# A change to a kernel

A Trainium2 kernel in raw Bass. Each change is traced through the code before it is run; then its result is given, and at the end why.

## The inputs

From the reference program:

~~~python
D_MODEL = 1024
BATCH = 1
SEQ = 256
DEPTH = 2
N_BRANCH = 4
HEAD_DIM = 64
BRANCH_WIDTH = D_MODEL // N_BRANCH
N_HEADS = BRANCH_WIDTH // HEAD_DIM
NORM_EPS = 1e-6
RW_DECAY_LORA = 64
RW_AAA_LORA = 64
RW_GATE_LORA = 128
RW_DECAY_SCALE = 0.606531
RW_LN_EPS = 64e-5
SB_BLOCK = 128
RET_CHUNK = 128
RET_GN_EPS = 1e-5
ROPE_BASE = 10000.0
CONV_WIDTH = 31
CONV_LN_EPS = 1e-5
D_FF = 2816
N_EXPERTS = 8
TOP_K = 2
D_FF_EXPERT = 1408
MOE_BLOCK = 256
RW_IN = 3 * BRANCH_WIDTH + RW_DECAY_LORA + RW_AAA_LORA + RW_GATE_LORA
SB_IN = 3 * BRANCH_WIDTH
RET_IN = 4 * BRANCH_WIDTH
CONV_IN = 2 * BRANCH_WIDTH
N_IN = RW_IN + SB_IN + RET_IN + CONV_IN
MIX_SPLITS = [RW_IN, RW_IN + SB_IN, RW_IN + SB_IN + RET_IN]
RW_SPLITS = [BRANCH_WIDTH, 2 * BRANCH_WIDTH, 3 * BRANCH_WIDTH,
             3 * BRANCH_WIDTH + RW_DECAY_LORA, 3 * BRANCH_WIDTH + RW_DECAY_LORA + RW_AAA_LORA]
DEPTH_2 = 1
N_HEADS_2 = 8
N_KV_GROUPS = 2
GROUP_SIZE = N_HEADS_2 // N_KV_GROUPS
CMP_STRIDE = 16
def setup_inputs(seed=0):
    out = dict(first_inputs(seed))
    for name, value in second_inputs(seed + 1).items():
        if name != "x":
            out[name + "_2"] = value
    return out
def setup_inputs(seed=0):
    import zlib
    import numpy as np
    out = dict(_drawn_inputs(seed))
    spreads = {}
    factors = {'rw_w2': 3.013,
     'rw_k_k': 15.136,
     'rw_ln_b': 8.0,
     'sb_q_norm': 3.072,
     'sb_k_norm': 2.737,
     'conv_b': 7.087,
     'conv_ln_b': 8.0,
     'q_norm_gain_2': 8.0,
     'k_norm_gain_2': 8.0,
     'cmp_b1_2': 8.0,
     'lru_ba_2': 64.0,
     'lru_bx_2': 45.236,
     'rel_bias_2': 5.845}
    for name, (base, spread) in spreads.items():
        noise = np.random.default_rng([zlib.crc32(name.encode()), seed]).standard_normal(out[name].shape)
        drawn = base * np.exp(spread * noise) if base else spread * noise
        out[name] = __import__('jax').numpy.asarray(drawn.astype(out[name].dtype))
    for name, factor in factors.items():
        out[name] = (out[name] * factor).astype(out[name].dtype)
    return out
~~~

## The kernel

This version passes the check below. Parts that the changes do not touch are left out, as marked.

~~~python
import concourse.bass as bass
import numpy as np
from concourse import mybir
F32 = mybir.dt.float32
U32 = mybir.dt.uint32
I32 = mybir.dt.int32
F32R = mybir.dt.float32r
ALU = mybir.AluOpType
ACT = mybir.ActivationFunctionType
AX = mybir.AxisListType
P = 128
T = 256
# ... lines 13 to 18 left out
HD = 64
CH = 32
NCH = T // CH
# ... lines 22 to 25 left out
TAPS = 31
PAD = TAPS - 1
# ... lines 28 to 38 left out
SEC_AT = MOE_AT + EXPERTS * EXP_BLOCKS
# ... lines 40 to 45 left out
PCOL = {}
_at = 0
for _name, _n in [("norm_mix", 8), ("norm_ffn", 8), ("mu", 8), ("w0", 2), ("a0", 2), ("k_k", 2), ("k_a", 2),
                  ("r_k", 2), ("rw_ln_w", 2), ("rw_ln_b", 2), ("sb_q", 1), ("sb_k", 1), ("ret_gn", 2),
                  ("dw", 2 * TAPS), ("conv_b", 2), ("conv_ln_w", 2), ("conv_ln_b", 2), ("is_moe", 1),
# ... lines 51 to 55 left out
QCOL = {}
# ... lines 57 to 72 left out
def constants():
# ... lines 74 to 101 left out
    before = (same & (i[:, None] < i[None, :])).astype(np.float32)
    upto = (same & (i[:, None] <= i[None, :])).astype(np.float32)
    put("grams", np.stack([-before, upto, before, upto], 1))
    put("negstrict", -before.T)
    put("resets", np.tile((np.arange(T) % CH != 0).astype(np.float32), (P, 1)))
    put("eps", np.tile(np.array([NORM_EPS, NORM_EPS * HD, RW_LN_EPS, GN_EPS, 1.0, 0, 0, 0], np.float32), (P, 1)))
    put("iota", np.tile(np.arange(CAP, dtype=np.float32), (P, 1)))
    put("iota8", np.tile(np.arange(8, dtype=np.float32), (P, 1)))
    return c
SPARE_AT = 28704
PARAMS2_AT = 29120
class Plan:
    def __init__(self, nc, known):
        self.sem = {e: nc.alloc_semaphore(f"{e}_steps") for e in ("pe", "act", "dve", "pool", "sp")}
        self.count = dict.fromkeys(self.sem, 0)
        self.known = known
        self.steps = {}
        self.section = None
    def done(self, engine, name=None, by=1):
        self.count[engine] += by
        if name:
            assert (self.section, name) not in self.steps, name
            self.steps[self.section, name] = (engine, self.count[engine])
        return self.sem[engine], by
    def after(self, name, section=None):
        engine, n = self.known[section or self.section, name] if self.known is not None else ("pe", 1)
        return self.sem[engine], n
def program(nc, dram, known):
    plan = Plan(nc, known)
    after, done = plan.after, plan.done
# ... lines 132 to 149 left out
    banks = {n: nc.alloc_psum_tensor(f"bank_{n}", [P, 512], F32)[:, :] for n in ("P0", "P1", "Z0", "Z1", "O", "C", "Y", "X")}
# ... lines 151 to 153 left out
    C = lambda name, i=0, n=None: col(cst, CCOL, name, i, n)
# ... lines 155 to 188 left out
def carver(env):
    at = [0]
    def cut(*dims):
        n = int(np.prod(dims))
        a = env["arena"][:, at[0]:at[0] + n]
        at[0] += n
        assert at[0] <= env["arena"].shape[1], at[0]
        if len(dims) == 2:
            a = a.rearrange("p (a b) -> p a b", a=dims[0])
        elif len(dims) == 3:
            a = a.rearrange("p (a b c) -> p a b c", a=dims[0], b=dims[1])
        elif len(dims) == 4:
            a = a.rearrange("p (a b c d) -> p a b c d", a=dims[0], b=dims[1], c=dims[2])
        elif len(dims) == 5:
            a = a.rearrange("p (a b c d e) -> p a b c d e", a=dims[0], b=dims[1], c=dims[2], d=dims[3])
        return a
    cut.at = at
    return cut
def rounded(env, cut, name, a, n):
    start = -(-cut.at[0] // 8) * 8
    cut.at[0] = start + a * n
    assert cut.at[0] <= env["arena"].shape[1]
# ... lines 211 to 216 left out
def load_blocks(env, sp, first, last):
    for n in range(first, last):
# ... lines 219 to 221 left out
class Blocks:
    def __init__(self, env, pe, first, slots=None):
        self.env, self.pe, self.first, self.n, self.unreleased, self.splits = env, pe, first, 0, 0, 0
        self.slots = slots or env["w_hi"]
    def next(self):
        slot, r = (self.first + self.n) % RING, (self.first + self.n) // RING
# ... lines 228 to 232 left out
    def split(self, k=KD):
        slot, part = (self.first + self.n) % RING, self.splits % len(self.slots)
# ... lines 235 to 246 left out
class HiParts:
    def __init__(self, env, a, first, blocks, section=None, slots=None):
        self.slots = slots or env["w_hi"]
        self.env, self.a, self.first, self.blocks, self.n = env, a, first, blocks, 0
        self.done = env["sem"]("blocks_hi_parts_written", section)
    def upto(self, count):
        env, a = self.env, self.a
        for i in range(self.n, min(count, len(self.blocks))):
            n = self.first + self.blocks[i]
            slot = n % RING
            a.wait_ge(env["blk_in"][slot], (n // RING + 1) * 16)
            if i >= len(self.slots):
                a.wait_ge(env["blk_used"], self.first + self.blocks[i - len(self.slots)] + 1)
            elif self.first:
                a.wait_ge(env["blk_used"], self.first)
# ... lines 262 to 264 left out
class LoParts:
    def __init__(self, env, v, first, blocks, section=None, slots=None):
        self.slots = slots or env["w_hi"]
        self.env, self.v, self.first, self.blocks, self.n = env, v, first, blocks, 0
        self.hi_done = env["sem"]("blocks_hi_parts_written", section)
        self.done = env["sem"]("blocks_lo_parts_written", section)
    def upto(self, count):
        env, v = self.env, self.v
        for i in range(self.n, min(count, len(self.blocks))):
            slot = (self.first + self.blocks[i]) % RING
# ... lines 275 to 280 left out
def load_section(env):
    nc, dram, x, ring, banks = env["nc"], env["dram"], env["x"], env["ring"], env["banks"]
    after, done, ident, C = env["after"], env["done"], env["ident"], env["C"]
    cut = carver(env)
    cut.at[0] = SPARE_AT
# ... lines 286 to 308 left out
def mix_section(env, layer):
    nc, dram, x, banks, h_hi, h_lo = (env[n] for n in ("nc", "dram", "x", "banks", "h_hi", "h_lo"))
    after, done, C, eps, ident, col, plan = (env[n] for n in ("after", "done", "C", "eps", "ident", "col", "plan"))
    first = MIX1_AT if layer else 0
    P0, P1, Z0, Z1, BO, BC, BY, BX = (banks[n] for n in ("P0", "P1", "Z0", "Z1", "O", "C", "Y", "X"))
    pair = lambda b: b.rearrange("p (j t) -> p j t", j=2)
    quad = lambda b: b.rearrange("p (j t) -> p j t", j=4)
    cut = carver(env)
    prm = env["params"][:, layer]
    R = lambda name, i=0, n=1: col(prm, PCOL, name, i, n)
# ... lines 319 to 321 left out
    KR = cut(2, NCH, 2, P)
    BK = cut(2, 2, NCH, P)
    Vst = cut(NCH, HD)
    region_at = cut.at[0]
# ... lines 326 to 329 left out
    region_end = cut.at[0]
    yst, ysq = (M[:, i].rearrange("p a n -> p (a n)").rearrange("p (c v) -> p c v", c=NCH) for i in range(2))
    yT = MT[:, 0].rearrange("p a n -> p (a n)").rearrange("p (j t) -> p j t", j=2)
    cut.at[0] = region_at
# ... lines 334 to 336 left out
    assert cut.at[0] <= region_end + 512, (cut.at[0], region_end)
    cut.at[0] = max(cut.at[0], region_end)
    pv = praw.rearrange("p a b -> p (a b)")
    kp, kn, prev, sbn = (pv[:, i * 512:(i + 1) * 512].rearrange("p (j t) -> p j t", j=2) for i in range(4))
    vv, gg, bonus, sbq, sbk, sbo = (cut(2, T) for _ in range(6))
    values = cut(2, TT2, T)
    sbv, rv = values[:, 0], values[:, 1]
    rg, acc, scr = (cut(2, T) for _ in range(3))
    u = cut(2, PAD + T)
    az = cut(384)
    dec = cut(2, NCH)
    w0h, small = cut(4), cut(64)
    assert cut.at[0] <= SPARE_AT, cut.at[0]
    uflat, rflat = u.rearrange("p j t -> p (j t)"), rv.rearrange("p a t -> p (a t)")
    A1 = sbo.rearrange("p j t -> p (j t)").rearrange("p (i n) -> p i n", i=4)
    exz = vv.rearrange("p j t -> p (j t)")[:, 0:384]
    at_ = uflat[:, 0:384]
    S = rflat[:, 0:256].rearrange("p (a j n) -> p a j n", a=2, j=2)
    Se = rflat[:, 256:384].rearrange("p (j n) -> p j n", j=2)
    rhsn, sa = rflat[:, 384:448], rflat[:, 448:512]
    mview = merged.rearrange("p k t -> p (k t)")
    rq, rkk, rqr, rkr = (mview[:, i * 512:(i + 1) * 512].rearrange("p (j t) -> p j t", j=2) for i in range(4))
# ... lines 359 to 361 left out
    def sync(sp):
# ... lines 363 to 365 left out
        load_blocks(env, sp, first if layer else 3, first + MIX_BLOCKS)
    def gpsimd(g):
        if layer:
            g.wait_ge(*after("h2_lo_3", "mix0"))
        g.memset(praw[:, :, 0:1], 0.0).then_inc(*done("pool", "praw_zeroed"))
        if layer == 0:
# ... lines 372 to 377 stand in the diff
            hi, lo = blocks.split()
            for k in range(KD):
                if blocks.n == 1 and k % 2 == 0:
                    pe.wait_ge(*after(f"h_lo_{k // 2}"))
                mm = three_passes(pe, bank[:, j * T:(j + 1) * T], hi[:, k, :], lo[:, k, :], h_hi[:, k, :], h_lo[:, k, :],
                                  k == 0, k == KD - 1)
# ... lines 384 to 387 left out
        def project_values():
            for b in range(4):
                hi, lo = blocks.split(2)
                for i in range(2):
                    k = 2 * b + i
                    for a in range(TT2):
                        s = slice(a * P, (a + 1) * P)
# ... lines 395 to 401 left out
        for k in range(KD):
# ... lines 403 to 406 left out
            mm = pe.matmul(BX[:, 0:T], C("ones"), sqx[:, k, :], start=(k == 0), stop=(k == KD - 1))
# ... lines 408 to 436 left out
        take(BX, "kk_norm")
# ... lines 438 to 440 left out
        pe.matmul(BX, C("headones"), flat(scr), start=True, stop=True).then_inc(*done("pe", "kk_ss"))
# ... lines 442 to 461 left out
        take(BX, "sbq_rms")
        pe.wait_ge(*after("sbq_sq"))
        pe.matmul(BX, C("headones"), flat(sbo), start=True, stop=True).then_inc(*done("pe", "sbq_ss"))
        in_proj("conv_a")
        take(BX, "sbk_rms")
        pe.wait_ge(*after("sbk_sq"))
        pe.matmul(BX, C("headones"), flat(sbo), start=True, stop=True).then_inc(*done("pe", "sbk_ss"))
# ... lines 469 to 496 left out
                        if c == 0:
                            blocks.release(mm)
                mm.then_inc(*done("pe", f"p_{branch}_{q}"))
            blocks.unreleased += 2
        def gram(c):
            z = Z0 if c % 2 == 0 else Z1
            take(z, f"gram_{c}")
            for w in range(2):
                for j in range(2):
                    mm = pe.matmul(z[:, w * T:(w + 1) * T], BK[:, w, j, c, :],
                                   KR[:, j, c].rearrange("p w n -> p (w n)"), start=(j == 0), stop=(j == 1))
            mm.then_inc(*done("pe", f"p_gram_{c}"))
            if c % 4 == 0:
                take(BX, f"A_{c // 4}")
            for j in range(2):
                mm = pe.matmul(quad(BX)[:, c % 4, :], KR[:, j, c, 0, :], BK[:, 0, j, c, :], start=(j == 0), stop=(j == 1))
            if c % 4 == 3:
                mm.then_inc(*done("pe", f"p_A_{c // 4}"))
            o = BO if c % 2 == 0 else BC
            take(o, f"BK_{c}")
            for w in range(2):
                for j in range(2):
                    mm = pe.transpose(quad(o)[:, 2 * w + j, :], BK[:, w, j, c, :], ident)
            mm.then_inc(*done("pe", f"p_BK_{c}"))
        pe.wait_ge(*after("expanded"))
        for c in range(NCH):
# ... lines 523 to 526 left out
        def squares(g, k):
# ... lines 528 to 533 left out
            for i in range(4):
                mm = pe.matmul(quad(BC)[:, i, :], mt[i], m[i], start=True, stop=True)
            mm.then_inc(*done("pe", f"p_M_{g}_{k}"))
            if k < 4:
                take(BX, f"MT_{g}_{k}")
                for i in range(4):
                    mm = pe.matmul(quad(BX)[:, i, :], m[i], mt[i], start=True, stop=True)
                mm.then_inc(*done("pe", f"p_MT_{g}_{k}"))
        def inverse(g, k):
# ... lines 543 to 545 left out
            for i in range(4):
                mm = pe.matmul(quad(BY)[:, i, :], M[:, k % 2, i, :], TI[:, 4 * g + i, :], start=True, stop=True)
            mm.then_inc(*done("pe", f"p_TI_{g}_{k}"))
        def ret_scores(hh):
            z = Z0 if hh % 2 == 0 else Z1
            b, j = (hh % 2) * HD, hh // 2
            take(z, f"ret_s_{hh}")
# ... lines 553 to 555 left out
        def attend(hh, values, weights, ready, out_name):
            b, j = (hh % 2) * HD, hh // 2
            pe.wait_ge(*after(ready))
            pe.matmul(BO[b:b + HD, j * T:(j + 1) * T], values[:, 0, hh * HD:(hh + 1) * HD], weights[:, 0:T],
                      start=True, stop=False, skip_group_check=True)
            pe.matmul(BO[b:b + HD, j * T + P:(j + 1) * T], values[:, 1, hh * HD:(hh + 1) * HD], weights[:, T:T + P],
                      start=False, stop=True, skip_group_check=True).then_inc(*done("pe", out_name))
        pe.wait_ge(*after("rot_k"))
        ret_scores(0)
        squares(0, 1)
        gate(8)
        take(BO, "ret_o")
        for k in range(1, 5):
            inverse(0, k)
            if k < 4:
                squares(0, k + 1)
            attend(k - 1, rv, az if k % 2 else at_, f"ret_s_{k - 1}", f"p_ret_o_{k - 1}")
            if k < 4:
                ret_scores(k)
            gate(8 + k)
        squares(1, 1)
        gate(13)
        take(Z0, "ret_xc")
        pe.wait_ge(*after("ret_o"))
        pe.matmul(Z0, C("headones"), flat(rq), start=True, stop=True).then_inc(*done("pe", "ret_sum"))
        inverse(1, 1)
# ... lines 582 to 591 left out
        for j in range(2):
            mm = pe.matmul(Z0[:, 0:T], C("ones"), acc[:, j, :], start=(j == 0), stop=(j == 1))
# ... lines 594 to 603 left out
        apply("conv", acc, "conv_out")
# ... lines 605 to 612 left out
        def sb_cum(hh):
            z = Z0 if hh % 2 == 0 else Z1
            take(z, f"sb_a_{hh}")
            pe.matmul(z[:, 0:T], C("negtri"), az[:, 0:T], start=False, stop=False, skip_group_check=True)
            pe.matmul(z[:, T:T + P], C("negtri"), az[:, T:T + P], start=False, stop=False, skip_group_check=True)
            pe.matmul(z[:, P:T], C("negones"), az[:, T:T + P], start=False, stop=False, skip_group_check=True)
# ... lines 619 to 621 left out
        def scan_rhs(c):
            take(BC, f"rhs_{c}")
            if c:
                pe.wait_ge(*after(f"S_{c}"))
                for j in range(2):
                    pe.matmul(BC[:, 0:HD], KR[:, j, c, 0, :], S[:, c % 2, j, :], start=(j == 0), stop=False)
# ... lines 628 to 632 left out
        def scan_state(c):
            pe.wait_ge(*after(f"sa_{c}"))
            if c < NCH - 1:
                take(BC, f"S_{c + 1}")
                for j in range(2):
                    o = BC[:, (2 + j) * HD:(3 + j) * HD]
                    pe.matmul(o, BK[:, 0, j, c, :], sa, start=True, stop=False)
                    mm = pe.matmul(o, BK[:, 1, j, c, :], Vst[:, c, :], start=False, stop=True)
                mm.then_inc(*done("pe", f"p_S_{c + 1}"))
            y = BY[:, c * HD:(c + 1) * HD]
            if c:
                for j in range(2):
                    pe.matmul(y, KR[:, j, c, 1, :], S[:, c % 2, j, :], start=(j == 0), stop=False)
# ... lines 646 to 673 left out
        for c in range(NCH):
# ... lines 675 to 684 left out
            if c % 2 == 1:
                attend(hh, sbv, at_, f"sb_a_{hh}", f"sb_o_{hh}")
# ... lines 687 to 723 left out
    def scalar(a):
# ... lines 725 to 729 left out
        hi = HiParts(env, a, first, MIX_SPLIT)
# ... lines 731 to 738 left out
        act(az[:, 0:T], BX[:, 0:T], ACT.Sqrt, "x_rms", scale=1.0 / D, bias=eps("norm"))
# ... lines 740 to 767 left out
        act(kn, pair(BX), ACT.Sqrt, "kk_norm")
# ... lines 769 to 785 left out
        act(acc, rg, ACT.Tanh, "rg_th", scale=0.5)
        a.wait_ge(*after("sbq_ss"))
        act(sbn, pair(BX), ACT.Sqrt, "sbq_rms", bias=eps("sbq"))
# ... lines 789 to 791 left out
        act(u[:, :, PAD:PAD + T], pair(P1), ACT.Copy, "conv_a")
        a.wait_ge(*after("sbk_ss"))
        a.wait_ge(*after("sbq_n"))
        act(sbn, pair(BX), ACT.Sqrt, "sbk_rms", scale=1.0 / HD, bias=eps("norm"))
# ... lines 796 to 798 left out
        act(acc, pair(P0), ACT.Tanh, "conv_b", scale=0.5)
# ... lines 800 to 806 left out
        for c in range(NCH):
            hi.upto(28 + c)
            a.wait_ge(*after(f"p_BK_{c}"))
            act(BK[:, :, :, c, :], quad((BO, BC)[c % 2]).rearrange("p (w j) n -> p w j n", w=2), ACT.Copy, f"BK_{c}")
# ... lines 811 to 813 left out
        def m_copy(g, k):
            a.wait_ge(*after(f"p_M_{g}_{k}"))
            act(M[:, k % 2], quad(BC), ACT.Copy, f"M_{g}_{k}")
# ... lines 817 to 842 left out
        act(scr, acc, ACT.Square, "conv_sq")
        m_copy(1, 4)
        a.wait_ge(*after("conv_ss"))
        act(at_[:, 0:T], Z1[:, 0:T], ACT.Sqrt, "conv_std", scale=1.0 / T, bias=eps("gn"))
        a.wait_ge(*after("conv_lin"))
        act(scr, acc, ACT.Tanh, "conv_th", scale=0.5)
        for c in range(NCH):
            hh = c // 2
            if c % 2 == 0:
                hi.upto(44 + 12 * c // 8)
                a.wait_ge(*after(f"sb_z_{hh}"))
                act(exz, (Z0, Z1)[hh % 2][:, 0:384], ACT.Abs)
                act(exz, exz, ACT.Exp, scale=-1.0)
                act(exz, exz, ACT.Ln, f"sb_ln_{hh}", bias=eps("one"))
            if c % 2 == 1:
# ... lines 858 to 861 left out
                act(at_, (Z0, Z1)[hh % 2][:, 0:384], ACT.Exp, f"sb_a_{hh}")
# ... lines 863 to 888 left out
        act(az[:, 0:T], Z0[:, 0:T], ACT.Sqrt, "x2_rms", scale=1.0 / D, bias=eps("norm"))
        h_part("h2_hi", "h2")
    def vector(v):
# ... lines 892 to 895 left out
        ts = lambda out, a0, s1, s2, op0, op1=None, name=None: link(
            v.tensor_scalar(out, a0, s1, s2, op0) if op1 is None else v.tensor_scalar(out, a0, s1, s2, op0, op1), name)
        stt = lambda out, a0, s, a1, op0, op1, name=None: link(
            v.scalar_tensor_tensor(out=out, in0=a0, scalar=s, in1=a1, op0=op0, op1=op1), name)
        MUL, ADD, SUB, MAX = ALU.mult, ALU.add, ALU.subtract, ALU.max
        lo = LoParts(env, v, first, MIX_SPLIT)
        def h_part(name, hi_name, q):
            v.wait_ge(*after(f"{hi_name}_{q}"))
            k = slice(2 * q, 2 * q + 2)
            tt(h_lo[:, k, :], merged[:, k, :], h_hi[:, k, :].bitcast(F32), SUB, f"{name}_{q}")
        def normed(gain, name):
            link(v.reciprocal(az[:, 0:T], az[:, 0:T]))
            for k in range(KD):
                stt(merged[:, k, :], x[:, k, :], R(gain, k), az[:, 0:T], MUL, MUL, f"{name}_{k // 2}" if k % 2 else None)
# ... lines 910 to 916 left out
        ts(w0h, R("w0", 0, 4), 0.5, None, MUL, name="w0h")
        v.wait_ge(*after("praw_zeroed"))
        for q in range(4):
# ... lines 920 to 922 left out
            for j in range(2):
                out = vv[:, j, :] if q == 2 else pm[:, 2 * q + j - (2 if q == 3 else 0), :]
                stt(out, scr[:, j, :], R("mu", 2 * q + j), praw[:, 2 * q + j, 1:T + 1], MUL, ADD,
                    "v" if q == 2 and j else None)
        for j in range(2):
            ts(kk[:, j, :], pm[:, 2 + j, :], R("k_k", j), None, MUL, name="kkr" if j else None)
        lo.upto(12)
        v.wait_ge(*after("lora_g_th"))
        ts(pm[:, 5, :], pm[:, 5, :], 0.5, 0.5, MUL, ADD, name="lora_g_in")
        v.wait_ge(*after("thw"))
        ts(sig, sig, 0.5, 0.5, MUL, ADD)
# ... lines 934 to 939 left out
        ts(av, av, 0.5, 0.5, MUL, ADD)
        for j in range(2):
            ts(kp[:, j, :], av[:, j, :], 1.0, R("k_a", j), SUB, MUL)
        stt(kp, kp, 1.0, pm[:, 2:4, :], ADD, MUL)
        v.wait_ge(*after("kk_norm"))
        for j in range(2):
            stt(scr[:, j, :], pm[:, j, :], R("r_k", j), kp[:, j, :], MUL, MUL, "rkr" if j else None)
        lo.upto(14)
        ts(kn, kn, 1e-12, None, MAX)
# ... lines 949 to 956 left out
        for hh in range(4):
            lo.upto(18 + hh)
            j, b, c0 = hh // 2, (hh % 2) * HD, hh * CH
            tt(KR[b:b + HD, j, :, 0, c0:c0 + CH], chunks(kk, j, b), chunks(eM, j, b), MUL)
            tt(KR[b:b + HD, j, :, 1, c0:c0 + CH], chunks(pm, j, b), chunks(eP, j, b), MUL)
            tt(BK[b:b + HD, 0, j, :, c0:c0 + CH], chunks(kk, j, b), chunks(av, j, b), MUL)
            tt(BK[b:b + HD, 1, j, :, c0:c0 + CH], chunks(kp, j, b), chunks(eN, j, b), MUL,
# ... lines 964 to 975 left out
        ts(acc, acc, 0.5, 0.5, MUL, ADD)
        tt(rg, rg, acc, MUL, "rg_silu")
        v.wait_ge(*after("sbq_rms"))
        link(v.reciprocal(sbn, sbn))
        stt(sbq, sbq, R("sb_q"), sbn, MUL, MUL, "sbq_n")
# ... lines 981 to 983 left out
        stt(sbk, sbk, R("sb_k"), sbn, MUL, MUL, "sbk_n")
        cos, sin = (C(n).unsqueeze(1).broadcast_to([P, 2, T]) for n in ("cos", "sin"))
        for raw, out, bank, swap, name in ((rq, rqr, BO, "swap_q", "rot_q"), (rkk, rkr, BC, "swap_k", "rot_k")):
            tt(out, raw, cos, MUL)
            v.wait_ge(*after(swap))
            tt(scr, pair(bank), sin, MUL, name)
# ... lines 990 to 1004 stand in the diff
            tt(G[:, c], quad((Z0, Z1)[c % 2]), C("grams").rearrange("p (a n) -> p a n", a=4), MUL, f"gram_{c}")
            if c % 4 == 3:
                g = c // 4
                v.wait_ge(*after(f"p_A_{g}"))
# ... lines 1009 to 1015 stand in the diff
        def mt_copy(g, k):
            v.wait_ge(*after(f"p_MT_{g}_{k}"))
            link(v.tensor_copy(MT[:, k % 2], quad(BX)), f"MT_{g}_{k}")
        def inverse_add(g, k):
            v.wait_ge(*after(f"p_TI_{g}_{k}"))
            t = TI[:, 4 * g:4 * g + 4, :]
            tt(t, t, quad(BY), ADD, f"TI_{g}_{k}")
        def ret_s(hh):
            z, out = (Z0, Z1)[hh % 2], (az, at_)[hh % 2]
            v.wait_ge(*after(f"p_ret_s_{hh}"))
            if hh >= 2:
                v.wait_ge(*after(f"p_ret_o_{hh - 2}"))
            d = C("decay", hh * T, T)
            tt(out[:, 0:T], z[:, 0:T], d, MUL)
            tt(out[:, T:T + P], z[:, T:T + P], d[:, 0:P], MUL, f"ret_s_{hh}")
        def apply(branch, slot, banks2, pairs=range(4)):
            for q in pairs:
                v.wait_ge(*after(f"p_{branch}_{q}"))
                bank = pair(banks2[q % 2])
                last = branch == "rw"
                gt = gates[:, slot, 2 * q:2 * q + 2, :]
                out = merged[:, 2 * q:2 * q + 2, :]
                if branch == "ret":
                    stt(out, gt, 1.0, bank, ADD, MUL, f"applied_{branch}_{q}")
                else:
                    stt(scr, gt, 1.0, bank, ADD, MUL, f"applied_{branch}_{q}")
                    tt(out, out, scr, ADD, f"merged_{q}" if last else None)
                    if last and q:
                        h_part("m_lo", "m_hi", q - 1)
            if last:
# ... lines 1046 to 1050 left out
        mt_copy(0, 1)
        lo.upto(37)
        for k in range(1, 5):
            inverse_add(0, k)
            lo.upto(37 + k)
            if k < 3:
# ... lines 1057 to 1062 stand in the diff
        lo.upto(42)
        v.wait_ge(*after("ret_sum"))
        stt(rkk, pair(Z0), -1.0 / HD, rq, MUL, ADD, "ret_xc")
        inverse_add(1, 1)
        mt_copy(1, 2)
        lo.upto(43)
        v.wait_ge(*after("ret_std"))
        link(v.reciprocal(rq, rq))
        for j in range(2):
            stt(rkk[:, j, :], rkk[:, j, :], R("ret_gn", j), rq[:, j, :], MUL, MUL)
# ... lines 1073 to 1077 left out
        for j in range(2):
            stt(acc[:, j, :], Z0[:, 0:T], -1.0 / T, acc[:, j, :], MUL, ADD, "conv_xc" if j else None)
        inverse_add(1, 3)
        v.wait_ge(*after("conv_std"))
        link(v.reciprocal(at_[:, 0:T], at_[:, 0:T]))
        for j in range(2):
            stt(acc[:, j, :], acc[:, j, :], R("conv_ln_w", j), at_[:, 0:T], MUL, MUL)
        for j in range(2):
            ts(acc[:, j, :], acc[:, j, :], R("conv_ln_b", j), None, ADD, name="conv_lin" if j else None)
# ... lines 1087 to 1089 left out
        ts(scr, scr, 0.5, 0.5, MUL, ADD)
        tt(acc, acc, scr, MUL, "conv_out")
        apply("ret", 1, (P1, P0), range(2, 4))
        apply("conv", 0, (P1, P0))
        for c in range(NCH):
            hh = c // 2
            v.wait_ge(*after(f"p_rhs_{c}"))
            ts(rhsn, BC[:, 0:HD], -1.0, None, MUL, name=f"rhs_{c}")
            if c and c < NCH - 1:
                for j in range(2):
                    ts(Se[:, j, :], S[:, c % 2, j, :], dec[:, j, c:c + 1], None, MUL)
# ... lines 1101 to 1106 left out
            if c % 2 == 0:
                v.wait_ge(*after(f"sb_ln_{hh}"))
                stt(az, z, 0.0, exz, MAX, ADD, f"sb_sp_{hh}_raw")
                for o in (0, T):
                    tt(az[:, o:o + P], az[:, o:o + P], C("strictT"), MUL, f"sb_sp_{hh}" if o else None)
            lo.upto(44 + (12 * c + 12) // 8)
            if c < NCH - 1:
                v.wait_ge(*after(f"p_S_{c + 1}"))
                for j in range(2):
                    o = BC[:, (2 + j) * HD:(3 + j) * HD]
                    d = dec[:, j, c:c + 1]
                    if c == 0:
                        ts(S[:, 1, j, :], o, d, None, MUL, name="S_1" if j else None)
                    else:
                        stt(S[:, (c + 1) % 2, j, :], o, d, Se[:, j, :], MUL, ADD, f"S_{c + 1}" if j else None)
# ... lines 1122 to 1125 left out
        ts(small[:, 0:8], small[:, 0:8], 1.0 / HD, None, MUL)
# ... lines 1127 to 1139 left out
        for j in range(2):
            ts(yT[:, j, :], yT[:, j, :], R("rw_ln_w", j), R("rw_ln_b", j), MUL, ADD)
# ... lines 1142 to 1146 left out
        if layer:
            tt(env["router_gain"], R("router", 0, 64).rearrange("p (k e) -> p k e", k=KD),
               R("norm_ffn", 0, 8).unsqueeze(2).broadcast_to([P, KD, EXPERTS]), MUL, "router_gain")
        for q in range(4):
# ... lines 1151 to 1153 left out
            stt(xs, pair((P1, P0)[q % 2]), 0.5, xs, MUL, ADD, f"x_{q}")
# ... lines 1155 to 1171 left out
def gathered_sections(env):
    x, wt, parts, banks, rg, rt = (env[n] for n in ("x", "wt", "parts", "banks", "router_gain", "token_rms"))
    after, done, C, eps, ident, col, plan = (env[n] for n in ("after", "done", "C", "eps", "ident", "col", "plan"))
    P0, P1, Z0, Z1, BO, BC, BY, BX = (banks[n] for n in ("P0", "P1", "Z0", "Z1", "O", "C", "Y", "X"))
# ... lines 1176 to 1180 left out
    cut = carver(env)
# ... lines 1182 to 1191 left out
    env["overflow_at"] = cut.at[0]
# ... lines 1193 to 1199 left out
    assert cut.at[0] <= PARAMS2_AT, cut.at[0]
    squares = ysb[:, 0:512]
    cut.at[0] = PARAMS2_AT
# ... lines 1203 to 1205 left out
    tm_bank = lambda a, half: (BO, BC, BY, BX)[2 * a + half]
    gather_banks = (P0, P1, Z0, Z1, BO, BC, BY, BX)
# ... lines 1208 to 1217 left out
    def routing_gpsimd(g):
        g.wait_ge(*after("x_3", "mix1"))
        for k in range(KD):
            g.tensor_scalar(xg[:, k, :], x[:, k, :], gain(k), None, ALU.mult).then_inc(*done("pool", f"xg_{k}"))
# ... lines 1222 to 1278 left out
    def routing_vector(v):
# ... lines 1280 to 1283 left out
        ts = lambda out, a0, s1, s2, op0, op1=None, name=None: link(
            v.tensor_scalar(out, a0, s1, s2, op0) if op1 is None else v.tensor_scalar(out, a0, s1, s2, op0, op1), name)
        stt = lambda out, a0, s, a1, op0, op1, name=None: link(
            v.scalar_tensor_tensor(out=out, in0=a0, scalar=s, in1=a1, op0=op0, op1=op1), name)
        MUL, ADD, SUB, MAX = ALU.mult, ALU.add, ALU.subtract, ALU.max
# ... lines 1289 to 1294 left out
        for logits, m, iu, oh in ((lg, m1, i1u, oh1), (lg2, m2, i2u, oh2)):
            second = oh is oh2
            if second:
                stt(lg2, oh1, NEG, lg, MUL, ADD)
# ... lines 1299 to 1312 left out
        def low_parts(half):
            for t in range(TT2):
                v.wait_ge(*after(f"htm_hi_{half}_{t}"))
                c = slice(half * 512, (half + 1) * 512)
                stt(htm[1][:, t, c], tm_bank(t, half), rt[:, t:t + 1], htm[0][:, t, c].bitcast(F32), MUL, SUB, f"htm_lo_{half}_{t}")
        low_parts(0)
        v.wait_ge(*after("ranks"))
        stt(rank, Z0[:, 0:16].rearrange("p (a e) -> p a e", a=2), 1.0, chosen, ADD, MUL)
        ts(rank, rank, 1.0, None, SUB)
        link(v.tensor_reduce(most[:, 0:1], Z0[:, 16:24], AX.X, MAX))
        ts(most[:, 1:2], most[:, 0:1], CAP + 0.5, float(EXPERTS), ALU.is_gt, MUL)
# ... lines 1324 to 1330 left out
        ts(g12[:, 0, :], dm, 1.0, None, ADD)
# ... lines 1332 to 1336 left out
        stt(wt, rank, CAP - 0.5, w8, ALU.is_gt, MUL, "weights")
    def sync(sp):
        load_blocks(env, sp, MOE_AT + RING, SEC_AT + RING)
    def tensor(pe):
# ... lines 1341 to 1351 left out
        def group(e, g, first, last):
            bank, rows = group_banks[g % 2], 8 // group_blocks(g)
            for b in range(first, last):
# ... lines 1355 to 1362 left out
            if last == group_blocks(g):
# ... lines 1364 to 1370 left out
        def down(e, f):
            hi, lo = blocks.split(2)
            pe.wait_ge(*after(f"hidT_lo_{e}_{f // 2}"))
            for half, bank in enumerate((BY, BX)):
# ... lines 1375 to 1426 left out
    def scalar(a):
# ... lines 1428 to 1437 left out
        for e in range(EXPERTS):
# ... lines 1439 to 1452 left out
            for half, bank in enumerate((BY, BX)):
# ... lines 1454 to 1457 left out
    def vector(v):
# ... lines 1459 to 1462 left out
        ts = lambda out, a0, s1, s2, op0, op1=None, name=None: link(
            v.tensor_scalar(out, a0, s1, s2, op0) if op1 is None else v.tensor_scalar(out, a0, s1, s2, op0, op1), name)
        stt = lambda out, a0, s, a1, op0, op1, name=None: link(
            v.scalar_tensor_tensor(out=out, in0=a0, scalar=s, in1=a1, op0=op0, op1=op1), name)
        MUL, ADD, SUB, MAX = ALU.mult, ALU.add, ALU.subtract, ALU.max
# ... lines 1468 to 1509 left out
def dense_section(env):
    x, banks, h_hi, h_lo = (env[n] for n in ("x", "banks", "h_hi", "h_lo"))
    after, done, ident, plan = (env[n] for n in ("after", "done", "ident", "plan"))
# ... lines 1513 to 1515 left out
    cut = carver(env)
    cut.at[0] = SPARE_AT
# ... lines 1518 to 1521 left out
    def tensor(pe):
# ... lines 1523 to 1538 left out
        def down(f):
            hi, lo = blocks.split()
            pe.wait_ge(*after(f"hid_lo_{f}"))
            last = f == tiles - 1
            for d in range(KD):
                mm = three_passes(pe, out_banks[d // 2][:, (d % 2) * T:(d % 2 + 1) * T], hi[:, d, :], lo[:, d, :],
                                  hid_hi[:, f % 3, :], hid_lo[:, f % 3, :], f == 0 and d % 2 == 0, last and d % 2 == 1)
                if d == 0:
                    blocks.release(mm)
                if last and d % 2:
                    mm.then_inc(*done("pe", f"out_{d // 2}"))
            if not last:
# ... lines 1551 to 1566 left out
    def vector(v):
        lo = env["dense_lo_parts"]
        lo.upto(2)
        for f in range(tiles):
            lo.upto(3 * f + 3)
            v.wait_ge(*after(f"silu_{f}"))
            v.tensor_tensor(hid, sl[:, f % 3, :], hid_banks[f % 3][:, T:2 * T], ALU.mult).then_inc(*done("dve", f"hid_{f}"))
# ... lines 1574 to 1581 left out
        for q in range(4):
            v.wait_ge(*after(f"out_{q}"))
            xs = x[:, 2 * q:2 * q + 2, :]
            v.tensor_tensor(xs, xs, out_banks[q].rearrange("p (j t) -> p j t", j=2), ALU.add).then_inc(*done("dve", f"x_{q}"))
    return dict(sync=sync, tensor=tensor, scalar=scalar, vector=vector)
def overflow_section(env):
# ... lines 1588 to 1591 left out
    up_banks, Z0, Z1 = (banks["P0"], banks["P1"]), banks["Z0"], banks["Z1"]
# ... lines 1593 to 1597 left out
    cut = carver(env)
    h = cut(KD, T)
    cut.at[0] = env["overflow_at"]
# ... lines 1601 to 1655 left out
    def vector(v):
# ... lines 1657 to 1661 left out
        with v.Fori(0, EXPERTS) as e:
            v.tensor_tensor(we, wt[:, :, e], rt, ALU.mult).then_inc(weight_copied, 1)
            v.wait_ge(weight_copied, v.snap(e + 1))
            for g in range(GROUPS):
                v.wait_ge(gated, v.snap(e * (2 * GROUPS) + (2 * g + 2)))
                for t in range(TT2):
                    ins = v.scalar_tensor_tensor(out=hid[:, t, 0:wide(g)], in0=up_banks[t][:, wide(g):2 * wide(g)],
                                                 scalar=we[:, t:t + 1], in1=sl[:, t, 0:wide(g)], op0=ALU.mult, op1=ALU.mult)
# ... lines 1670 to 1674 left out
        for q in range(4):
            xs = x[:, 2 * q:2 * q + 2, :]
            v.tensor_tensor(xs, xs, out_banks[q].rearrange("p (j t) -> p j t", j=2), ALU.add).then_inc(zeroed, 1)
    return dict(sync=sync, tensor=tensor, scalar=scalar, vector=vector)
def second_section(env):
    nc, dram, x, banks, h_hi, h_lo = (env[n] for n in ("nc", "dram", "x", "banks", "h_hi", "h_lo"))
    after, done, C, eps, ident, col, plan = (env[n] for n in ("after", "done", "C", "eps", "ident", "col", "plan"))
    P0, P1, Z0, Z1, BO, BC, BY, BX = (banks[n] for n in ("P0", "P1", "Z0", "Z1", "O", "C", "Y", "X"))
    pair = lambda b: b.rearrange("p (j t) -> p j t", j=2)
    cut = carver(env)
    cut.at[0] = PARAMS2_AT
    prm = cut(QN)
    cut.at[0] = 0
    R = lambda name, i=0, n=1: col(prm, QCOL, name, i, n)
# ... lines 1689 to 1722 left out
    assert cut.at[0] <= PARAMS2_AT, cut.at[0]
    ysb = tabs.rearrange("p h n -> p (h n)")[:, 0:TT2 * D].rearrange("p (a n) -> p a n", a=TT2)
    first = SEC_AT
    vec_dram = dram["bias_vec"]
    def sync(sp):
        sp.wait_ge(env["sem"]("vec_stored", "routing"), 16)
        sp.wait_ge(*after("x_3", "moe"))
        for a, (at, n) in enumerate(((0, P), (P, T))):
            for hh in range(8):
                src = bass.AP(vec_dram.tensor, hh * 512 + (P if a == 0 else 0), [[1, P], [1, n]])
                sp.dma_start(tabs[:, hh, at:at + n], src).then_inc(*done("sp", by=16))
# ... lines 1734 to 1744 left out
    def tensor(pe):
        blocks = Blocks(env, pe, first)
# ... lines 1747 to 1751 left out
        take(BX, "x_rms")
        for k in range(KD):
            if k % 2 == 0:
                pe.wait_ge(*after(f"sqx_{k // 2}"))
            mm = pe.matmul(BX[:, 0:T], C("ones"), sqx[:, k, :], start=(k == 0), stop=(k == KD - 1))
# ... lines 1757 to 1768 left out
        def values(bank):
            for b in range(2):
                hi, lo = blocks.split(4)
                for i in range(4):
                    k = 4 * b + i
                    for a in range(TT2):
                        s = slice(a * P, (a + 1) * P)
# ... lines 1776 to 1800 left out
        take(BX, "k_rms")
        pe.wait_ge(*after("k_sq"))
        pe.matmul(BX, C("headones"), sqx[:, 4:6, :].rearrange("p j t -> p (j t)"), start=True, stop=True)\
# ... lines 1804 to 1825 left out
        w2 = R("w2", 0, 256).rearrange("p (i u d) -> p i u d", i=2, u=2)
# ... lines 1827 to 1855 left out
        for b in range(2):
            take((BY, BX)[b], f"csc_{b}")
            for i in range(8):
                j, a = i // 2, i % 2
                mm = pe.matmul((BY, BX)[b][:, i * NC:(i + 1) * NC], q[b * HD:(b + 1) * HD, j, a * P:(a + 1) * P],
# ... lines 1861 to 1863 left out
        wa, wx = (R(n, 0, 512).rearrange("p (j n) -> p j n", j=4) for n in ("wa", "wx"))
# ... lines 1865 to 1875 left out
        for b in range(4):
            bank = (BC, BO, BY, BX)[b]
# ... lines 1878 to 1900 left out
        def gather(n):
            hn, br_ = n // 2, n % 2
            j, b = hn // 2, hn % 2
            bank = (BO, BX)[j // 2]
# ... lines 1905 to 1962 left out
    def scalar(a):
# ... lines 1964 to 1974 left out
        act(rms, BX[:, 0:T], ACT.Sqrt, "x_rms", scale=1.0 / D, bias=eps("norm"))
# ... lines 1976 to 2003 left out
        act(mg[:, 0:2, :], pair(BX), ACT.Sqrt, "k_rms", scale=1.0 / HD, bias=eps("norm"))
        a.wait_ge(*after("p_brT"))
        act(brg.rearrange("p a n -> p (a n)"), BY[:, T:T + 48], ACT.Sigmoid, "brg")
        for i, name in enumerate(("k", "v")):
            hi.upto(13 + 2 * i)
            a.wait_ge(*after(f"p_hid_{name}"))
            for half in range(2):
                act(hid[:, i, half].rearrange("p g c -> p (g c)"), (BC, BO)[i][:, half * 2 * NC:(half + 1) * 2 * NC],
                    ACT.Silu, f"hid_{name}" if half else None, bias=R("b1", 2 * i + half))
# ... lines 2013 to 2036 left out
        for n, out, bias in (("r", ru, "ba"), ("i", iu, "bx")):
            for half in range(2):
                a.wait_ge(*after(f"p_lru_{n}{half}"))
                for j in range(2):
                    act(out[:, 2 * half + j, :], (Z0, Z1)[half][:, j * T:(j + 1) * T], ACT.Sigmoid,
                        f"lru_{n}{half}" if j else None, bias=R(bias, 2 * half + j))
# ... lines 2043 to 2076 left out
    def vector(v):
# ... lines 2078 to 2081 left out
        ts = lambda out, a0, s1, s2, op0, op1=None, name=None: link(
            v.tensor_scalar(out, a0, s1, s2, op0) if op1 is None else v.tensor_scalar(out, a0, s1, s2, op0, op1), name)
        stt = lambda out, a0, s, a1, op0, op1, name=None: link(
            v.scalar_tensor_tensor(out=out, in0=a0, scalar=s, in1=a1, op0=op0, op1=op1), name)
        MUL, ADD, SUB, MAX = ALU.mult, ALU.add, ALU.subtract, ALU.max
        lo = env["second_lo_parts"]
        def h_part(name, hi_name, src, i):
            v.wait_ge(*after(f"{hi_name}_{i}"))
            k = slice(2 * i, 2 * i + 2)
# ... lines 2091 to 2093 left out
        for k in range(KD):
            stt(hn[:, k, :], x[:, k, :], R("gain", k), rms, MUL, MUL, f"h_{k // 2}" if k % 2 else None)
# ... lines 2096 to 2098 left out
        lam = R("lambda", 0, 4)
        stt(sp8[:, 0:4], lam, -1.0, lam, MUL, MAX, name="lam_abs")
        def spread(i, name):
# ... lines 2102 to 2105 left out
            link_pe = R("pe", 16 * i, 16).unsqueeze(2).broadcast_to([P, 16, NC])
# ... lines 2107 to 2118 left out
        for j in range(2):
# ... lines 2120 to 2122 left out
            stt(q[:, 2 * j:2 * j + 2, :], q[:, 2 * j:2 * j + 2, :], R("q_gain"), s, MUL, MUL, f"q{j}_n")
        v.wait_ge(*after("k_rms"))
        link(v.reciprocal(mg[:, 0:2, :], mg[:, 0:2, :]))
        for i in range(2):
            stt(kk[:, i, :], kk[:, i, :], R("k_gain", 1 + i), mg[:, i, :], MUL, MUL, "k_n" if i else None)
        v.wait_ge(*after("p_hid_k"))
        lo.upto(15)
        for g in range(2):
            tok = bass.AP(kvv.tensor, kvv[:, g, 0:1].offset, [kvv.ap[0], [2, 16], [16, NC]])
            tt(blk[:, :, g, :], tok, R("pe", 16, 16).unsqueeze(2).broadcast_to([P, 16, NC]), ADD, "blk_v" if g else None)
# ... lines 2133 to 2135 left out
        stt(kc[:, 0:NC], kc[:, 0:NC], R("k_gain", 0), rms[:, 16:16 + NC], MUL, MUL, "kc")
        v.wait_ge(*after("lam_exp"))
        y, z, z2, acc = (sp8[:, 4 * i:4 * i + 4] for i in range(1, 5))
        ts(acc, y, 2.0, None, ADD)
        link(v.reciprocal(acc, acc))
        tt(z, y, acc, MUL)
        tt(z2, z, z, MUL)
        ts(acc, z2, 1.0 / 17, 1.0 / 15, MUL, ADD)
        for n in (13, 11, 9, 7, 5, 3, 1):
            tt(acc, acc, z2, MUL)
            ts(acc, acc, 1.0 / n, None, ADD)
        tt(acc, acc, z, MUL)
        ts(z, lam, -1.0, 0.0, MUL, MAX)
        stt(acc, acc, 2.0, z, MUL, ADD)
        ts(sp8[:, 36:40], acc, -4.0, None, MUL, name="lam")
        for half in range(2):
            lo.upto(21 if half else 20)
            v.wait_ge(*after(f"u{half}"))
            for j in (2 * half, 2 * half + 1):
                ts(uc[:, j, :], up[:, j, 0:T], R("conv_w", 4 * j), R("conv_b", j), MUL, ADD)
                for k in range(1, 4):
                    stt(uc[:, j, :], up[:, j, k:k + T], R("conv_w", 4 * j + k), uc[:, j, :], MUL, ADD,
# ... lines 2158 to 2164 left out
        for b in range(2):
            v.wait_ge(*after(f"p_csc_{b}"))
            tt(sc[:, 8 * b:8 * b + 8, :], (BY, BX)[b][:, 0:8 * NC].rearrange("p (i c) -> p i c", i=8),
# ... lines 2168 to 2176 left out
        for a_ in range(2):
            s = sc.rearrange("p (h a) c -> p a h c", a=2)[:, a_]
            tt(s, s, R("cmp_ok", 16 * a_, NC).unsqueeze(1).broadcast_to([P, 8, NC]), MUL, "cprob" if a_ else None)
# ... lines 2180 to 2185 left out
        def softmax_out(n):
# ... lines 2187 to 2193 left out
            for i, (o0, w) in enumerate(((0, P), (P, T))):
                ts(pr[:, o0:o0 + w], pr[:, o0:o0 + w], fac[:, c + i:c + i + 1], None, MUL,
                   name=f"prob_{n}" if i else None)
        lo.upto(25)
        for b in range(4):
            v.wait_ge(*after(f"p_pcT_{b}"))
            link(v.tensor_copy(pcT[0:NC, 2 * b:2 * b + 2, :].rearrange("p h t -> p (h t)"), (BC, BO, BY, BX)[b][0:NC, :]),
# ... lines 2201 to 2204 left out
        for n in range(16):
# ... lines 2206 to 2210 left out
            if 1 <= n <= 8 and n % 2:
                j = n // 2
                rec = lrec[:, j, :]
                ts(rec, ru[:, j, :], -1.0, 1.0, MUL, ADD)
                link(v.reciprocal(rec, rec))
                stt(ru[:, j, :], ru[:, j, :], 1.0, rec, ADD, MUL)
                stt(tmp[:, j, :], tmp[:, j, :], 2.0, rec, MUL, MUL)
# ... lines 2218 to 2224 left out
        for i in range(2):
            v.wait_ge(*after("p_o_15" if i else "p_o_7"))
            tt(o[:, 2 * i:2 * i + 2, :], gn[:, 2 * i:2 * i + 2, :], pair((BO, BX)[i]), MUL, f"o_{i}")
        for name, gate in (("yb", mg), ("ya", mga)):
            for i in range(4):
# ... lines 2230 to 2233 left out
                if name == "yb":
                    stt(out, g2, 1.0, bank, ADD, MUL, f"yb_{i}")
                else:
                    stt(tmp[:, 0:2, :], g2, 1.0, bank, ADD, MUL, f"ya_{i}")
# ... lines 2238 to 2241 left out
        for i in range(4):
# ... lines 2243 to 2245 left out
            stt(xs, pair((P1, P0)[i % 2]), 0.5, xs, MUL, ADD, f"x_{i}")
# ... lines 2247 to 2261 left out
def lay_out(i):
# ... lines 2263 to 2270 left out
    for l in range(LAYERS):
# ... lines 2272 to 2279 left out
        else:
            for e in range(EXPERTS):
                w1, w3, c = i["moe_w1"][0][e], i["moe_w3"][0][e], _rowblocks(i["moe_w2"][0][e])
                for kind, n in expert_order():
                    cols = slice(256 * n, min(256 * n + 256, FF_TILES * P))
# ... lines 2285 to 2300 left out
    for l in range(LAYERS):
# ... lines 2302 to 2313 left out
        put("dw", i["conv_dw"][l].reshape(TAPS, 2, P).transpose(2, 1, 0).reshape(P, 2 * TAPS))
# ... lines 2315 to 2365 left out
    _, steps = build(None)
    nc, _ = build(steps)
    return _run(nc, [arrays], core_ids=[0]).results[0]["out"]
~~~

## The check

Each version is built for the chip and then run in the instruction-level simulator with its race detector on. The run must end, and the outputs must be finite and agree with the reference within bounds. A version can fail by a data race, a semaphore race, a deadlock, NaN or inf, wrong values, a read of memory that it has not written, or a refusal by the build. The simulator fills memory that was never written with NaN and refuses most reads of bytes that still belong to an earlier tile.

## Change 1, to the kernel above

~~~diff
--- before.py
+++ after.py
@@ -372,6 +372,17 @@
             g.memset(KR, 0.0).then_inc(*done("pool"))
         g.memset(BK, 0.0).then_inc(*done("pool"))
         g.memset(u[:, :, 0:PAD], 0.0).then_inc(*done("pool", "zeroed"))
+        g.wait_ge(*after("conv_in"))
+        for k in range(TAPS):
+            for j in range(2):
+                w = R("dw", j * TAPS + k)
+                tap = f"conv_tap_{k}_{j}"
+                if k == 0:
+                    g.tensor_scalar(acc[:, j, :], u[:, j, 0:T], w, None, ALU.mult).then_inc(*done("pool", tap))
+                else:
+                    g.wait_ge(*after(f"conv_tap_{k - 1}_{j}"))
+                    g.scalar_tensor_tensor(out=acc[:, j, :], in0=u[:, j, k:k + T], scalar=w, in1=acc[:, j, :], op0=ALU.mult,
+                                           op1=ALU.add).then_inc(*done("pool", tap if k < TAPS - 1 or j == 0 else "conv_taps"))
     def tensor(pe):
         blocks = Blocks(env, pe, first)
         def project(bank, j, name=None):
@@ -990,15 +1001,7 @@
             tt(out, out, scr, ADD, name + "_in")
         lo.upto(28)
         v.wait_ge(*after("conv_b"))
-        stt(u[:, :, PAD:PAD + T], acc, 1.0, u[:, :, PAD:PAD + T], ADD, MUL)
-        def taps(first, last):
-            for k in range(first, last):
-                for j in range(2):
-                    w = R("dw", j * TAPS + k)
-                    if k == 0:
-                        ts(acc[:, j, :], u[:, j, 0:T], w, None, MUL)
-                    else:
-                        stt(acc[:, j, :], u[:, j, k:k + T], w, acc[:, j, :], MUL, ADD)
+        stt(u[:, :, PAD:PAD + T], acc, 1.0, u[:, :, PAD:PAD + T], ADD, MUL, "conv_in")
         for c in range(NCH):
             lo.upto(28 + c)
             v.wait_ge(*after(f"p_gram_{c}"))
@@ -1009,7 +1012,6 @@
                 A = M[:, 0] if g == 0 else A1
                 tt(A, quad(BX), C("negstrict").unsqueeze(1).broadcast_to([P, 4, P]), MUL, f"A_{g}")
             lo.upto(29 + c)
-            taps(4 * c, min(4 * c + 4, TAPS))
         def inverse_start(g):
             tt(TI[:, 4 * g:4 * g + 4, :], G[:, 4 * g:4 * g + 4, 0, :], ident.unsqueeze(1).broadcast_to([P, 4, P]), ADD,
                f"TI_{g}_0")
@@ -1057,6 +1059,7 @@
                 mt_copy(0, k + 1)
             if k < 4:
                 ret_s(k)
+        v.wait_ge(*after("conv_taps"))
         for j in range(2):
             ts(acc[:, j, :], acc[:, j, :], 0.5, R("conv_b", j), MUL, ADD, name="conv_y" if j else None)
         mt_copy(1, 1)
~~~

### Trace

1. The diff, hunk by hunk.
- Hunk 1 adds to `gpsimd(g)` a wait on `conv_in`, then 31 × 2 instructions on `acc[:, j, :]` reading `u[:, j, k:k+T]` and the `dw` columns. They are named `conv_tap_{k}_{j}`, the last one `conv_taps`, all on the `pool` semaphore.
- Hunk 2 removes `taps` from the vector engine and names the gating `stt` on `u` as `conv_in`.
- Hunk 3 removes the call `taps(4 * c, ...)` from the chunk loop over `c`.
- Hunk 4 adds `v.wait_ge(*after("conv_taps"))` before `conv_y`, after the loop `for k in range(1, 5)`.

2. Names and counts. For k = 0 the code takes the `tensor_scalar` branch and registers `conv_tap_0_0` and `conv_tap_0_1`. For k = 1, j = 0 it waits for `conv_tap_0_0`; for k = 15, j = 1 it waits for `conv_tap_14_1`. For k = 30, j = 0 the name is `conv_tap_30_0`; for j = 1 the condition `k < TAPS - 1 or j == 0` is false, so the name is `conv_taps`. That instruction waits for `conv_tap_29_1`, which exists. No wait asks for `conv_tap_30_1`. Every increment is 1 on a single in-order engine, and `done` counts them in the same order. The names agree.

3. Do the Pool instructions see one another's writes? Each `scalar_tensor_tensor` reads `acc[:, j, :]`, last written by the tap of the same `j`. The Trainium skill's GPSIMD page warns that consecutive Pool instructions are no barrier between cores. Here every reader waits for its writer's completion count, and the partitions are the same on both sides. The chain is ordered.

4. Operands. `acc` and `u` come from `cut(...)`, so they are in SBUF, and `w` is a `[P, 1]` column of the SBUF parameters. No PSUM operand appears, so the ban on GpSimd touching PSUM is not met. `tensor_scalar` with such a column already stands in `routing_gpsimd`. For `scalar_tensor_tensor` on this engine the Trainium skill does not say, and no printed line uses it; a small doubt remains. Shapes are [P, 256] for output, input and accumulator; at k = 30 the slice is `30:286`, which ends exactly at PAD + T = 286.

5. Inputs of the first tap. `act(acc, pair(P0), ACT.Tanh, "conv_b", ...)` writes `acc`; the vector engine waits for `conv_b`, reads `acc`, writes `u[:, :, 30:286]`, and increments as `conv_in`. Pool waits for that, so overwriting `acc` comes after its read, and the right part of `u` is complete. The pad `u[:, :, 0:30]` is written by Pool's own memset, named `zeroed`. Is that write complete before tap 0 reads it? The vector wait on `zeroed` would be ahead of the writes to `KR` and `BK`, in lines that are left out, so this is not settled by print. Both instructions are on Pool and use the same partitions, each of which belongs to one core.

6. Can Pool and the vector engine wait on each other? Pool waits for `conv_in` after it has issued `praw_zeroed` and `zeroed`. The vector engine's printed waits before `conv_in` are on `praw_zeroed` and on PE and ACT steps, none of them on a tap. After `conv_in` it waits for `conv_taps`, which needs only Pool. No cycle appears.

7. Who else uses `acc` while the taps run? Formerly the last taps, 28 to 30, were issued at c = 7, before the inverse loop. Between there and `conv_y` the printed vector lines touch `G`, `M`, `A1`, `TI`, `MT`, `az`, `at_`, and no `acc`. The next use, `ts(acc[:, j, :], acc[:, j, :], 0.5, ...)`, is behind the new wait. For `acc` the hand-over back holds.

8. Who else uses `u`? This is the other source of each tap, and it has an alias: `uflat = u.rearrange("p j t -> p (j t)")` and `at_ = uflat[:, 0:384]`. One `j` takes 286 columns, so `at_` covers all of `u[:, 0, 0:286]` and `u[:, 1, 0:98]`. Which steps write `at_` before the wait on `conv_taps`?

9. `ret_s(hh)` selects `out = (az, at_)[hh % 2]`. For hh = 0 it is `az`, a separate cut of 384 columns. For hh = 1 it is `at_`: `tt(out[:, 0:T], z[:, 0:T], d, MUL)` writes columns 0 to 255 of `u[:, 0]`, and the second `tt` writes flat columns 256 to 383, that is `u[:, 0, 256:286]` and `u[:, 1, 0:98]`. In the loop `for k in range(1, 5)`, `if k < 4: ret_s(k)` runs it with k = 1 on the first trip, and with k = 3 on the third. The new wait stands after the whole loop.

10. Does anything else order that write behind Pool's reads? `ret_s(1)` waits for `p_ret_s_1`. On the PE that step follows `ret_scores(1)`, after `inverse(0, 1)`, `squares(0, 2)` and `attend(0, ...)`. Their printed waits are on ACT and vector steps such as `rot_k` and `ret_s_0`. The vector waits on the way are `p_MT_0_1` and `p_TI_0_1`, both from the PE. No printed line on PE, ACT or vector before `ret_s(1)` waits for any `conv_tap_*`. Lines 1046 to 1050 are left out. Before the change the order came from the vector queue itself, with its chained `link` steps, since taps and `ret_s` were both there. That order went away with the move.

11. Is the overlap real in time? Pool has 62 chained instructions of 256 columns, most with two tensor inputs at about 2.6 cycles per element, so about 0.55 µs each plus dispatch: some 35 µs or more. The vector engine has eight chunk steps and a few inverse steps left before `ret_s(1)`. So tap reads may well see retention scores in place of the convolution input, and in any case nothing orders the pair. The consumer side is touched too: `attend(1, rv, at_, ...)` reads `at_`, but Pool never writes `u` there, so only `acc` would be wrong.

12. Remaining places. `az` is not read by Pool. The `dw` columns are parameters, already loaded when the vector engine used them earlier. The arena's size does not change.

13. Weighing. The unordered pair is Pool's read of `u[:, j, k:k+T]` for the taps against the vector write of `at_` in `ret_s(1)`, in both layers. It is present on every schedule for the race detector; wrong values would be only a consequence. A refusal of `scalar_tensor_tensor` on Pool is a lesser possibility. The forecast is a data race.

Verdict before the run: it fails with a data race (chance of passing: 4 in 100).

### Result

The version was refused by the build.

~~~text
ValueError: I-525: Engine Pool is invalid for TensorScalarPtr instruction. Must be DVE. A scalar_tensor_tensor runs only on the Vector engine (DVE), and the compiler refuses the program. Use nc.vector.scalar_tensor_tensor
  line 167, in program: run_sections(env, load=load_section(env), mix0=mix_section(env, 0), dense=dense_section(env),
  line 185, in run_sections: block.gpsimd(program_of("gpsimd"))
  line 182, in program: programs[engine](eng)
  line 384, in gpsimd: g.scalar_tensor_tensor(out=acc[:, j, :], in0=u[:, j, k:k + T], scalar=w, in1=acc[:, j, :], op0=ALU.mult,
~~~

## Trying a fix

The message refuses the first `g.scalar_tensor_tensor` of hunk 1, line 384: Pool may not run it, only the Vector engine. Step 4 left this as a doubt. The line runs for k = 1 to 30 and j = 0, 1, so 60 instructions are at fault. A repair that keeps the taps on Pool must form product and sum separately: `tensor_scalar` with a column, as tap 0 does, then `tensor_tensor`. The product needs a buffer; `scr` is last used by the rotation before `conv_in`, and next by printed lines after `conv_y`, so no new cut is needed. The refusal also hid the race of steps 9 and 10: `ret_s(1)` writes `at_`, which lies on `u`, before the wait on `conv_taps`. That wait belongs before `ret_s(1)`.

~~~diff
--- before.py
+++ after.py
@@ -382,6 +382,8 @@
                 else:
                     g.wait_ge(*after(f"conv_tap_{k - 1}_{j}"))
-                    g.scalar_tensor_tensor(out=acc[:, j, :], in0=u[:, j, k:k + T], scalar=w, in1=acc[:, j, :], op0=ALU.mult,
-                                           op1=ALU.add).then_inc(*done("pool", tap if k < TAPS - 1 or j == 0 else "conv_taps"))
+                    g.tensor_scalar(scr[:, j, :], u[:, j, k:k + T], w, None, ALU.mult).then_inc(*done("pool", f"conv_prod_{k}_{j}"))
+                    g.wait_ge(*after(f"conv_prod_{k}_{j}"))
+                    g.tensor_tensor(acc[:, j, :], scr[:, j, :], acc[:, j, :], ALU.add).then_inc(
+                        *done("pool", tap if k < TAPS - 1 or j == 0 else "conv_taps"))
     def tensor(pe):
         blocks = Blocks(env, pe, first)
@@ -1059,6 +1061,7 @@
                 mt_copy(0, k + 1)
             if k < 4:
+                if k == 1:
+                    v.wait_ge(*after("conv_taps"))
                 ret_s(k)
-        v.wait_ge(*after("conv_taps"))
         for j in range(2):
             ts(acc[:, j, :], acc[:, j, :], 0.5, R("conv_b", j), MUL, ADD, name="conv_y" if j else None)
~~~

Both remaining Pool operations are separate multiply and add steps, and each product waits for the previous sum of its `j` before it reuses `scr`. The moved wait orders all reads of `u` before `ret_s(1)` and still precedes `conv_y`. Pool needs nothing after `conv_in`, so no cycle arises. The added increments are counted by `done`. The main risk is a left-out use of `scr` during the taps; a pass is likely. Chance of passing: 86 in 100.

The patched version passed the check.

The run confirms that Pool accepts the separate multiply and add, and that `scr` can hold the products; the first try took `scr` to be free there, which is likely, but left-out lines stand between. The patch cures the refusal; it was not run on a chip. The moved wait was not tested alone, so the hidden race stays unproven by a run. Given up: the taps no longer overlap `ret_s(1)` or the vector engine's later trips. The try's count of 60 instructions is for one mix section; the two layers together have 120.

## Why change 1 failed

What decides is which engine may issue the opcode, and the build applies that rule while the program is still being written. At k = 0 both `g.tensor_scalar` calls are accepted; the first refused call is k = 1, j = 0, before any semaphore or race is examined. Before the change the same operation was issued as `stt` through `v.scalar_tensor_tensor`, and being on the vector engine protected it.

On a chip. The build refuses this version, so no program exists and nothing reaches a chip.

The trace in hindsight. Step 4 met the fault and left it as "a small doubt". Every printed call of this operation in the kernel before the change is on `v`, while the printed Pool compute uses `g.tensor_scalar` and `g.memset`. That is a hint, not proof; the builder's engine rule would have settled it.

Step 13 then ranked the race first. A refusal ends the build before the race detector starts, so an engine doubt is met before any race.

The second fault, in steps 8 to 10, holds by the printed aliases, though step 10 rests in part on left-out lines. No run showed it. The patched version does not have it: `ret_s(1)` now stands behind the wait on `conv_taps`. The 35 µs of step 11 is an estimate and was not timed. The list of vector waits in step 10 is short: on the first trip `mt_copy(0, k + 1)` also waits for `p_MT_0_2` before `ret_s(1)`; that step is on the PE too, so it does not order the taps.

To carry over. When an instruction moves to another engine, check first that its opcode is allowed there: on Pool a `scalar_tensor_tensor` is refused, while `tensor_scalar` followed by `tensor_tensor` was accepted. Check also which aliases of its operands the old engine's queue order and chained steps had kept safe.
